# A change to a kernel

A Trainium2 kernel in raw Bass. Each change is traced through the code before it is run; then its result is given, and at the end why.

## The inputs

From the reference program:

~~~python
D_MODEL = 1024
BATCH = 1
SEQ = 1024
DEPTH = 2
N_A = max(1, DEPTH // 2)
N_B = DEPTH - N_A
D_CONV = D_MODEL
CONV_K = 3
N_HEADS = 16
HEAD_DIM = D_MODEL // N_HEADS
D_ATTN = N_HEADS * HEAD_DIM
Q_BLOCK = 128
EPS = 1e-6
DEPTH_2 = 1
CHUNK = 64
POOL_WINDOWS = (2, 4, 8, 16)
N_POOL_GROUPS = len(POOL_WINDOWS)
POOL_GROUP_DIM = D_MODEL // 8
POOL_DIM = N_POOL_GROUPS * POOL_GROUP_DIM
N_HEADS_2 = 8
HEAD_DIM_2 = D_MODEL // 16
V_HEAD_DIM = 2 * HEAD_DIM_2
QK_DIM = N_HEADS_2 * 2 * HEAD_DIM_2
V_DIM = N_HEADS_2 * V_HEAD_DIM
IN_DIM = POOL_DIM + 2 * QK_DIM + V_DIM
D_FF = 4 * D_MODEL
N_BRANCHES = 2
_drawn_inputs = setup_inputs
def setup_inputs(seed=0):
    out = dict(first_inputs(seed))
    for name, value in second_inputs(seed + 1).items():
        if name != "x":
            out[name + "_2"] = value
    return out
def setup_inputs(seed=0):
    import zlib
    import numpy as np
    out = dict(_drawn_inputs(seed))
    spreads = {}
    factors = {'a_mod_b': 3.24,
     'a_norm_g': 3.092,
     'kv_mod_b': 8.0,
     'kv_norm_g': 8.0,
     'b_mod_b': 7.354,
     'b_norm_g': 8.0,
     'g_k_2': 3.519,
     'g_sub_2': 2.973,
     'b_gate_2': 8.0,
     'pool_scale_2': 3.918}
    for name, (base, spread) in spreads.items():
        noise = np.random.default_rng([zlib.crc32(name.encode()), seed]).standard_normal(out[name].shape)
        drawn = base * np.exp(spread * noise) if base else spread * noise
        out[name] = __import__('jax').numpy.asarray(drawn.astype(out[name].dtype))
    for name, factor in factors.items():
        out[name] = (out[name] * factor).astype(out[name].dtype)
    return out
~~~

## The kernel

This version passes the check below. Parts that the changes do not touch are left out, as marked.

~~~python
from contextlib import ExitStack
import numpy as np
import concourse.bass as bass
from concourse import mybir
F32 = mybir.dt.float32
F32R = mybir.dt.float32r
ALU = mybir.AluOpType
ACT = mybir.ActivationFunctionType
AX_X = mybir.AxisListType.X
ds = bass.ds
P = 128
D = 1024
S = 1024
KT = D // P
ST = S // P
HALF = 512
DFF = 4 * D
FFQ = DFF // D
EPS = 1e-6
HD = 64
# ... lines 21 to 24 left out
C_QZ = C_KV + 2 * KT
C_BOUT = C_QZ + 2 * KT
C_POOL = C_BOUT + KT
C_GA = C_POOL + 4
C_GRP = C_GA + KT
C_GP = C_GRP + 1
C_QKV2 = C_GP + 2 * KT
C_AB = C_QKV2 + 3 * KT
C_WO = C_AB + KT
C_FF = C_WO + KT
N_CHUNKS = C_FF + FFQ * 2 * KT
N_MODS_A = 2 * KT
N_MODS = 8 * KT
MODS_J = (N_MODS - N_MODS_A) // KT
_V = {}
# ... lines 40 to 46 stand in the diff
K_ID, K_TRI, K_BD, K_DIST, K_LAM = 0, 128, 256, 384, 384 + S
NC_ = K_LAM + 4 * HD
POOL_W = (2, 4, 8, 16)
PADW = 16
# ... lines 51 to 57 stand in the diff
    USED[_name] = _at
    _at = tuple(x + y for x, y in zip(_at, _k))
_q = USED["qz"]
USED["qz"] = (_q[0] - 1, _q[1] + 1, _q[2])
FILL = {name: KT * n for n, name in enumerate(("a", "kv", "qz", "y", "mix", "ab", "ffn"))}
SCALED = {name: KT * n for n, name in enumerate(("a", "kv", "qz", "mix", "ffn"))}
class Links:
    def __init__(self, eng, sem):
        self.eng, self.sem, self.n = eng, sem, 0
        self.i = self.per = self.k = None
    def round(self, i, per):
        self.i, self.per, self.k = i, per, 0
# ... lines 70 to 73 left out
    def __call__(self, ins):
        ins.then_inc(self.sem, 1)
        if self.i is None:
# ... lines 77 to 83 left out
GROUPS = np.cumsum([len(range(0, t + 1, 4)) for t in range(ST)]).tolist()
# ... lines 85 to 90 left out
def block_kernel(nc, xt, cb, vecs, consts, mods, wst, out):
    with ExitStack() as ctx:
        def sem(name):
            return ctx.enter_context(nc.semaphore(name))
        at = [nc.sbuf_base]
        def place(name, cols, dt=F32, where=at):
            where[0] = (where[0] + 31) // 32 * 32
            t = nc.alloc_sbuf_tensor_at(name, [P, cols], dt, offset=where[0])
            where[0] += cols * 4
            assert where[0] <= nc.sbuf_usable_end, (name, where[0] - nc.sbuf_usable_end)
            return t
        X_AT = at[0]
        X = place("X", KT * S)
# ... lines 104 to 106 left out
        WH = [place(f"WH{i}", D, F32R) for i in range(2)]
        WL = [place(f"WL{i}", D, F32R) for i in range(2)]
# ... lines 109 to 113 left out
        IDF = place("IDF", P)
        IDR = place("IDR", P, F32R)
        TRIR = place("TRIR", P, F32R)
        ONES = place("ONES", P)
        SM = place("SM", 16)
        EPSC = place("EPSC", 1)
# ... lines 120 to 123 left out
        TMP = [place(f"TMP{i}", S + (0 if i in (2, 3) else PADW)) for i in range(5)]
# ... lines 125 to 130 left out
        GH = place("GH", KT * S, F32R)
        GL = place("GL", KT * S, F32R)
        r = [SCR0]
        KSH, KSL, VSH, VSL = (place(n, S, F32R, r) for n in ("KSH", "KSL", "VSH", "VSL"))
        VST = place("VST", S, F32, r)
        r = [SCR0]
        YPH = place("YPH", 4 * S, F32R, r)
        YPL = place("YPL", 4 * S, F32R, r)
        MXH = place("MXH", 4 * S, F32R, r)
        MXL = place("MXL", 4 * S, F32R, r)
        r = [ATT0]
        bQH, bQL = ([place(f"b{n}{i}", S, F32R, r) for i in range(2)] for n in ("QH", "QL"))
        bZS = [place(f"bZS{i}", S, F32, r) for i in range(2)]
        bKH, bKL, bVH, bVL = ([place(f"b{n}{i}", S, F32R, r) for i in range(2)] for n in ("KH", "KL", "VH", "VL"))
        bC = [place(f"bC{i}", S + 8, F32, r) for i in range(2)]
        bB = [place(f"bB{i}", S, F32, r) for i in range(4)]
# ... lines 147 to 151 left out
        STG = {name: [nc.alloc_sbuf_tensor_at(f"STG{name}{i}", [P, S], F32, offset=slots + 4 * S * n)
                      for i, n in enumerate(places)] for name, places in (("y", (6, 8, 10, 12)), ("ab", (0, 2, 4, 6)))}
        r = [ATT0]
        ATT = (ATT0 + 31) // 32 * 32
        dQH, dQL, dKH, dKL, dVH, dVL = ([place(f"d{n}{i}", S, F32R, r) for i in range(2)]
                                        for n in ("QH", "QL", "KH", "KL", "VH", "VL"))
        raw_at = [[ATT + (2 * n + i) * 4 * S for i in range(2)] for n in (1, 3, 5)]
        dQR, dKR, dVR = ([nc.alloc_sbuf_tensor_at(f"d{n}{i}", [P, S], F32, offset=a[i]) for i in range(2)]
                         for n, a in zip(("QR", "KR", "VR"), raw_at))
# ... lines 161 to 168 stand in the diff
        PAIR = [PS[:, p * S:(p + 1) * S] for p in range(4)]
        OSUM = (S + HALF, 2 * S + HALF)
        TB = 3 * S
        OB = 3 * S + HALF
        def scratch(name):
# ... lines 174 to 178 left out
        def turned_blocks(n):
            return PS[:, TB:TB + n * P].rearrange("p (k q) -> p k q", q=P)
        def row(t, i):
            return t[i] if isinstance(i, int) else t[ds(i, 1)].rearrange("a p c -> (a p) c")
        def kt(t, i):
            return t[:, i * S:(i + 1) * S] if isinstance(i, int) else t[:, ds(i * S, S)]
        def col(t, i):
            return t[:, i:i + 1] if isinstance(i, int) else t[:, ds(i, 1)]
        def vec(name, i=0):
            return col(VEC, i + _V[name])
# ... lines 189 to 198 left out
        free = [sem(f"free{p}") for p in range(3)]
        dve_link = sem("dve_link")
# ... lines 201 to 244 left out
        d_ld = sem("d_ld")
# ... lines 246 to 248 left out
        d_lo = sem("d_lo")
        d_rs = sem("d_rs")
        d_n = sem("d_n")
        d_v = sem("d_v")
        d_vt = sem("d_vt")
        d_hi = sem("d_hi")
# ... lines 255 to 260 stand in the diff
        d_atl = sem("d_atl")
        d_av = sem("d_av")
        d_o = sem("d_o")
        d_st = sem("d_st")
# ... lines 265 to 273 left out
        def _(sp):
# ... lines 275 to 278 left out
            sp.dma_start(VEC[:, :], vecs).then_inc(ld_c, 16)
            for g in range(4):
                sp.dma_start(X[:, 2 * g * S:2 * (g + 1) * S], xt[:, 2 * g * S:2 * (g + 1) * S]).then_inc(ld_x[g], 16)
                if g == 0:
                    sp.dma_start(IDF[:, :], consts[:, K_ID:K_ID + P]).then_inc(ld_c, 16)
                    sp.dma_start(T[0][:, 0:P], consts[:, K_TRI:K_TRI + P]).then_inc(ld_c, 16)
# ... lines 285 to 318 left out
            def operand_back(src, name):
                for k in range(KT - 2):
                    if k >= 4:
                        sp.wait_ge(f_lo, FILL[name] + k - 3)
                    sp.dma_start(STG[name][k % 4][:, :], src[k]).then_inc(back[k % 4], 16)
            def load_kv(j, par):
                for src, dst in ((k_hi, bKH), (k_lo, bKL), (v_hi, bVH), (v_lo, bVL)):
                    sp.dma_start(dst[par][:, :].bitcast(F32), row(src, j)).then_inc(b_ld, 16)
# ... lines 327 to 346 left out
            with sp.Fori(0, KT) as c:
                load_w(c + (C_BOUT + 2))
# ... lines 349 to 360 left out
                sp.wait_ge(free[(C_GP + 1) % 2], n + (USED["gp"][(C_GP + 1) % 2] + 1))
                sp.dma_start(row(m_p, n), T[2]).then_inc(gp_st, 16)
                sp.wait_ge(x_new, n + 1)
                sp.dma_start(row(x_d, n), kt(X, n)).then_inc(st_x, 16)
# ... lines 365 to 371 stand in the diff
                load_w(C_QKV2 + 2 + c)
            def store_outputs(j, par, norms):
                sp.wait_ge(d_n, norms)
                sp.dma_start(row(y_d, j), dOT[par][:, :]).then_inc(d_st, 16)
            def attention_d(j, par, first=False):
                load_w(3 * j + (C_QKV2 + 5))
                if not first:
                    store_outputs(j - 1, 1 - par, 3 * j + 2)
                load_w(3 * j + (C_QKV2 + 6))
                load_w(3 * j + (C_QKV2 + 7))
            attention_d(0, 0, first=True)
            with sp.Fori(0, (KT - 2) // 2) as i:
                for m in range(2):
                    attention_d(2 * i + (1 + m), 1 - m)
            sp.wait_ge(d_s, 2 * ST * (KT - 1))
            sp.wait_ge(d_st, 16 * (KT - 2) + 16)
            operand_back(y_d, "ab")
# ... lines 389 to 391 left out
            sp.wait_ge(f_lo, FILL["ab"] + KT)
            for n in range(KT):
# ... lines 394 to 397 left out
                load_w(C_AB + 2 + n)
# ... lines 399 to 402 left out
            with sp.Fori(0, KT // 2) as i:
                for m in range(2):
                    s = (C_FF + m) % 2
                    sp.wait_ge(free[s], i + (USED["ff"][s] + (2 * FFQ - 1) * KT // 2 + 1))
# ... lines 407 to 409 left out
        def _(pe):
            def mm3(dst0, lh, ll, RH, RL, k, start, stop):
                for l, rr, a, z in ((lh, RH, start, False), (lh, RL, False, False), (ll, RH, False, stop)):
                    for q in (0, HALF):
                        last = pe.matmul(PS[:, dst0 + q:dst0 + q + HALF], l, rr[:, k * S + q:k * S + q + HALF],
                                         start=a, stop=z)
                return last
            def step(c, slot, pair, RH, RL, k, nk=KT):
# ... lines 418 to 421 left out
                last = mm3(pair * S, WH[slot][:, b], WL[slot][:, b], RH, RL, k, k == 0, k == nk - 1)
                if k == nk - 1:
                    last.then_inc(chunk_done, 1)
# ... lines 425 to 449 left out
            def sum_squares(added, acc, dst=2 * S):
                pe.wait_ge(sq_added, added)
                for h in (0, HALF):
                    last = pe.matmul(PS[:, dst + h:dst + h + HALF], ONES[:, :], acc[:, h:h + HALF], start=True, stop=True)
                last.then_inc(ss, 1)
            pe.wait_ge(s_const, 1)
            for k in range(KT):
                pe.wait_ge(sq, k + 1)
                for h in (HALF, 0) if k == KT - 1 else (0, HALF):
                    last = pe.matmul(PS[:, 2 * S + h:2 * S + h + HALF], ONES[:, :], T[2 + k % 2][:, h:h + HALF],
                                     start=(k == 0), stop=(k == KT - 1))
                    if h:
                        last.then_inc(sq_added, 1)
                    elif k == KT - 1:
                        last.then_inc(ss, 1)
# ... lines 465 to 476 left out
            def kv_chunks(i, first=False):
                def turn_values():
                    pe.wait_ge(free[0], i + (u[0] + 1))
                    pe.wait_ge(free[2], i + u[2])
                    for t in range(ST):
                        b = slice(t * P, (t + 1) * P)
                        last = pe.transpose(PS[:, 2 * S + t * P:2 * S + (t + 1) * P], VST[:, b], IDF[:, :])
                    last.then_inc(kv_t, 1)
# ... lines 485 to 493 left out
            kv_chunks(0, first=True)
            with pe.Fori(1, KT) as i:
                kv_chunks(i)
            def score_parts(base, rows, q, n, QH, QL, KH, KL, open_bank=None):
# ... lines 498 to 505 stand in the diff
                if t == 1:
                    parts = [parts[i] for i in (0, 3, 4, 5, 1, 2)]
                for i, (kb, v, a) in enumerate(parts):
                    r = 1 if kb == t else 0
                    last = pe.matmul(PS[:, OB + (2 * n + r) * P:OB + (2 * n + 2) * P], v[:, kb * P:(kb + 1) * P],
                                     a[:, (2 * kb + r) * P:(2 * kb + 2) * P], start=(i == 0), stop=(i == len(parts) - 1))
                return last
# ... lines 513 to 519 left out
            def attention_b(j, par, fill=True, first=False):
                def turn(s, g):
# ... lines 522 to 526 left out
                    for n, kb in enumerate(blocks_of(s % ST, g)):
                        last = pe.transpose(PS[:, TB + n * P:TB + (n + 1) * P], bB[s % 4][:, kb * P:(kb + 1) * P], IDF[:, :])
                    last.then_inc(b_t, 1)
                def scores(s):
                    h, t = s // ST, s % ST
                    base = (1 + s % 2) * S
                    pe.wait_ge(free[1 + s % 2], ST * j + (u[1 + s % 2] + s // 2))
                    score_parts(base, slice(h * HD, (h + 1) * HD), slice(t * P, (t + 1) * P), (t + 1) * P,
# ... lines 535 to 591 left out
            for g in range(4):
# ... lines 593 to 598 left out
                last = mm3((g % 2) * S, WH[cg % 2][:, b], WL[cg % 2][:, b], MXH, MXL, g, True, True)
                last.then_inc(p_g if g < 3 else chunk_done, 1)
# ... lines 601 to 605 left out
            ud = USED["qkv2"]
            def group_sums(n):
                pe.wait_ge(d_sq, n)
                for h in (0, HALF):
                    last = pe.matmul(PS[:, h:h + HALF], dBD[:, :], dSQ[:, h:h + HALF], start=True, stop=True)
                last.then_inc(d_ss, 1)
            def turn_values(j, par):
                pe.wait_ge(d_v, j + 1)
                for t in range(ST):
                    b = slice(t * P, (t + 1) * P)
                    last = pe.transpose(PS[:, b], dVR[par][:, b], IDF[:, :])
                last.then_inc(d_vt, 1)
            def output_sums(n):
                pe.wait_ge(d_sq, n)
                for h, o in enumerate(OSUM):
                    last = pe.matmul(PS[:, o:o + HALF], ONES[:, :], dSQ[:, h * HALF:(h + 1) * HALF], start=True, stop=True)
                last.then_inc(d_ss, 1)
            pe.wait_ge(d_st, 16)
            for n in range(3):
                chunk(C_QKV2 + n, (C_QKV2 + n) % 2, 0, ud[0] + n)
                if n < 2:
                    group_sums(n + 1)
            def attention_d(j, par, fill=True, first=False):
                used = 3 * j + (ud[0] + 2)
                def turn(s, g):
                    if s < 0 and first or g >= len(GROUP_BLOCKS[s % ST]):
                        return
                    pe.wait_ge(d_a, ST * j + (s + 1))
                    if not (first and s == 0 and g == 0):
                        pe.wait_ge(d_atl, NG * j + (group_index(s) + g))
                    for n, kb in enumerate(blocks_of(s % ST, g)):
                        last = pe.transpose(PS[:, TB + n * P:TB + (n + 1) * P], dP0[s % 2][:, kb * P:(kb + 1) * P], IDF[:, :])
                    last.then_inc(d_t, 1)
# ... lines 639 to 652 stand in the diff
                    if not (first and s < 4):
                        pe.wait_ge(d_o, ST // 2 * j + (s + 1) // 2 - 2)
                    if s == 1:
                        pe.wait_ge(free[0], used + 1)
                    pe.wait_ge(d_atl, NG * j + group_index(s + 1))
# ... lines 658 to 660 left out
                def steps(n):
                    nonlocal k
                    for _ in range(n if fill else 0):
# ... lines 664 to 666 left out
                        step(3 * j + (C_QKV2 + 3 + c), (C_QKV2 + 3 * par + 3 + c) % 2, 0, HH, HL, k % KT)
                        k += 1
                pe.wait_ge(d_split, j + 1)
                for s in range(ST):
# ... lines 671 to 681 left out
                    if not fill and s >= 3:
                        next_chunk(C_AB, C_AB % 2, "ab", s - 3)
# ... lines 684 to 686 left out
                if fill:
                    return
                turn(ST - 1, 0)
                next_chunk(C_AB, C_AB % 2, "ab", ST - 3)
# ... lines 691 to 698 stand in the diff
                for m in range(2):
                    attention_d(2 * i + (1 + m), 1 - m)
            attention_d(KT - 1, 1, fill=False)
            next_chunk(C_AB, C_AB % 2, "ab", KT - 1)
            u = USED["ab"]
            pe.wait_ge(d_lo, KT)
            chunk(C_AB + 1, (C_AB + 1) % 2, 1, u[1])
            with pe.Fori(1, KT // 2) as i:
                for m in range(2):
                    chunk(2 * i + (C_AB + m), (C_AB + m) % 2, m, i + u[m])
            chunks("wo", C_WO, KT, GH, GL, operand=(g_lo, KT))
            sum_squares(5 * KT, T[1])
            u = USED["ff"]
# ... lines 712 to 725 left out
        def _(act):
            links = Links(act, act_link)
            def split_w(c, slot):
                act.wait_ge(ld_w, 16 * c + 16)
                if not (isinstance(c, int) and c == 0):
                    act.wait_ge(chunk_done, c)
                act.activation(WH[slot][:, :], WR0[:, :], ACT.Identity).then_inc(w_hi, 1)
            def root(dst, src, tmp):
                links(act.activation(tmp, src, ACT.Ln, bias=EPSC[:, 0:1], scale=1.0 / D))
                act.activation(dst, tmp, ACT.Exp, scale=-0.5).then_inc(rs, 1)
            def fill_hi(name, shift=None):
                for k in range(KT):
                    act.wait_ge(ftmp, SCALED[name] + k + 1)
                    kw = {} if shift is None else {"bias": col(MOD, shift + k)}
                    act.activation(kt(HH, k), T[2 + k % 2], ACT.Identity, **kw).then_inc(f_hi, 1)
                    if name == "a" and k == 0:
                        split_w1()
            def operand_hi(name, k, own):
# ... lines 744 to 746 left out
                src = STG[name][k % 4] if k < KT - 2 else own[k % 2]
                act.activation(kt(HH, k), src[:, :], ACT.Identity).then_inc(f_hi, 1)
            def split_w1():
                act.wait_ge(ld_w, 32)
                act.activation(WH[1][:, :], WR0[:, :], ACT.Identity).then_inc(w_hi, 1)
# ... lines 752 to 766 left out
            with act.Fori(0, KT) as j:
                act.wait_ge(chunk_done, 4 * j + 2)
                act.activation(T[2], PAIR[0], ACT.Identity).then_inc(free[0], 1)
# ... lines 770 to 777 left out
                act.activation(kt(GH, j), T[3], ACT.Identity).then_inc(g_hi, 1)
# ... lines 779 to 794 left out
            with act.Fori(0, KT) as i:
                act.wait_ge(chunk_done, 2 * i + (C_KV + 2))
                act.activation(VST[:, :], PAIR[0], ACT.Identity).then_inc(free[0], 1)
# ... lines 798 to 800 left out
                act.activation(VSH[:, :], PAIR[2], ACT.Identity).then_inc(kv_vh, 1)
                act.wait_ge(chunk_done, 2 * i + (C_KV + 3))
                act.wait_ge(st_k, 32 * i + 32)
                act.activation(KSH[:, :], PAIR[1], ACT.Identity).then_inc(kv_kh, 1)
# ... lines 805 to 808 left out
            act.activation(bQH[0][:, :], PAIR[0], ACT.Identity).then_inc(b_qh, 1)
# ... lines 810 to 812 left out
            def attention_b(j, par, fill=True, first=False):
                def turned(s, g):
# ... lines 815 to 820 left out
                    act.activation(at_blocks(ATH[s // 2 % 2], s % 2, bl[0], bl[-1] + 1), turned_blocks(len(bl)),
                                   ACT.Identity).then_inc(b_ath, 1)
                for s in range(2 * ST):
                    n = (s % ST + 1) * P
                    src = PS[:, (1 + s % 2) * S:(1 + s % 2) * S + n]
# ... lines 826 to 828 left out
                    act.activation(bC[s % 2][:, S - n:S], src, ACT.Sigmoid, scale=-HD ** -0.5).then_inc(b_c, 1)
                    turned(s - 3, 0)
                    act.activation(bB[s % 4][:, 0:n], src, ACT.Sigmoid, scale=HD ** -0.5).then_inc(free[1 + s % 2], 1)
# ... lines 832 to 836 left out
                    if fill and s == 5:
                        act.wait_ge(chunk_done, 2 * j + (C_QZ + 4))
                        act.activation(bQH[1 - par][:, :], PAIR[0], ACT.Identity).then_inc(b_qh, 1)
# ... lines 840 to 858 left out
            with act.Fori(0, KT // 2) as i:
                for m in range(2):
# ... lines 861 to 865 left out
                    act.activation(T[3], kt(X, 2 * i + m), ACT.Square, scale=vec("final_g", 2 * i + m)).then_inc(sq, 1)
# ... lines 867 to 869 left out
            act.activation(T[3], T[2], ACT.Exp, scale=-1.0).then_inc(ms2, 1)
# ... lines 871 to 873 left out
            act.activation(T[2], T[3], ACT.Exp, scale=-0.5).then_inc(rs, 1)
            fill_hi("mix")
            act.wait_ge(p_mx, 1)
            for g in range(4):
                c = C_POOL + g
                if g:
                    split_w(c + 1, (c + 1) % 2)
                act.wait_ge(chunk_done, c + 2)
                act.activation(TP, PAIR[c % 2], ACT.Identity).then_inc(free[c % 2], 1)
                act.wait_ge(p_mx, g + 2)
                act.activation(kt(MXH, g), T[3], ACT.Identity).then_inc(p_mh, 1)
            with act.Fori(0, KT // 2) as i:
                for m in range(2):
                    s = (C_GA + m) % 2
                    split_w(2 * i + (C_GA + m + 1), 1 - s)
                    act.wait_ge(chunk_done, 2 * i + (C_GA + m + 2))
                    act.activation(T[2], PAIR[s], ACT.Sigmoid, bias=vec("b_gate", 2 * i + (8 + m))).then_inc(free[s], 1)
                    act.wait_ge(ga_st, 32 * i + 16 * (m + 1))
            split_w(C_GRP + 1, (C_GRP + 1) % 2)
            for g in range(4):
# ... lines 894 to 897 left out
                act.activation(kt(YPH, g), PAIR[g % 2], ACT.Identity, scale=vec("pool_scale", g)).then_inc(p_yh, 1)
            s0, s1 = C_GP % 2, (C_GP + 1) % 2
            with act.Fori(0, KT) as n:
                split_w(2 * n + (C_GP + 1), s1)
                act.wait_ge(chunk_done, 2 * n + (C_GP + 2))
                act.activation(T[1], PAIR[s0], ACT.Sigmoid, bias=vec("b_gate", n)).then_inc(free[s0], 1)
                split_w(2 * n + (C_GP + 2), s0)
# ... lines 905 to 911 stand in the diff
                act.activation(raw[:, :], PAIR[0], ACT.Identity)
                if not (isinstance(n, int) and n == 1):
                    act.wait_ge(d_rs, n - 1)
                act.activation(dSQ[:, :], PAIR[0], ACT.Square).then_inc(d_sq, 1)
            def ln_d(n):
                act.wait_ge(d_ss, n)
                act.activation(dSQ[:, :], PAIR[0], ACT.Ln, bias=EPSC[:, 0:1], scale=1.0 / HD).then_inc(free[0], 1)
            def ln_outputs(n):
                act.wait_ge(d_ss, n)
                for h, o in enumerate(OSUM):
                    last = act.activation(dSQ[:, h * HALF:(h + 1) * HALF], PS[:, o:o + HALF], ACT.Ln,
                                          bias=EPSC[:, 0:1], scale=1.0 / P)
                last.then_inc(d_lo, 1)
            def exp_d(n, sem, count):
                act.wait_ge(sem, count)
                if not (isinstance(n, int) and n == 1):
                    act.wait_ge(d_n, n - 1)
                act.activation(dRS[:, :], dSQ[:, :], ACT.Exp, scale=-0.5).then_inc(d_rs, 1)
            def hi_d(dst, src, n):
                act.wait_ge(d_n, n)
                act.activation(dst[:, :], src[:, :], ACT.Identity).then_inc(d_hi, 1)
            def stage_values(c, par):
                act.wait_ge(chunk_done, c + 2)
                act.activation(dVR[par][:, :], PAIR[0], ACT.Identity).then_inc(d_v, 1)
            act.wait_ge(d_lam, 3)
            for n, (hi, raw) in enumerate(((dQH[0], dQR[0]), (dKH[0], dKR[0]))):
                split_w(C_QKV2 + n + 1, (C_QKV2 + n + 1) % 2)
                squares_d(C_QKV2 + n, raw, n + 1)
                ln_d(n + 1)
                exp_d(n + 1, free[0], ud[0] + n + 1)
                hi_d(hi, raw, n + 1)
            split_w(C_QKV2 + 3, (C_QKV2 + 3) % 2)
            stage_values(C_QKV2 + 2, 0)
            def attention_d(j, par, fill=True, first=False):
                used = 3 * j + (ud[0] + 2)
                nxt = 1 - par
                def turned(s, g):
# ... lines 949 to 954 left out
                    act.activation(at_blocks(ATH[s // 2 % 2], s % 2, bl[0], bl[-1] + 1), turned_blocks(len(bl)),
                                   ACT.Identity).then_inc(d_ath, 1)
                for s in range(ST):
                    if fill and s == 5:
                        hi_d(dQH[nxt], dQR[nxt], 3 * j + 3)
                    if fill and s == 7:
                        hi_d(dKH[nxt], dKR[nxt], 3 * j + 4)
# ... lines 962 to 964 left out
                        turned(s - 1, 1)
                    if s == 2 and not first:
                        ln_outputs(3 * j + 2)
                    if fill and s in (4, 6):
# ... lines 969 to 978 stand in the diff
                        act.wait_ge(d_vt, j + 1)
                        act.activation(dVH[par][:, :], PAIR[0], ACT.Identity).then_inc(d_hi, 1)
                        if fill:
                            split_w(3 * j + (C_QKV2 + 4), (C_QKV2 + 3 * par + 4) % 2)
                        if not first:
                            act.wait_ge(d_o, ST // 2 * j)
                            act.wait_ge(d_rs, 3 * j + 1)
                            act.activation(dSQ[:, :], dOT[nxt][:, :], ACT.Square).then_inc(d_sq, 1)
                    if s == 2 and not first:
                        exp_d(3 * j + 2, d_lo, j)
                    if not fill:
                        if s >= 2:
                            operand_hi("ab", s - 2, dOT)
                        if s == ST - 1:
                            operand_hi("ab", KT - 2, dOT)
                        continue
                    if s == 3:
                        squares_d(3 * j + (C_QKV2 + 3), dQR[nxt], 3 * j + 3)
                        split_w(3 * j + (C_QKV2 + 5), (C_QKV2 + 3 * par + 5) % 2)
                    if s == 4:
                        exp_d(3 * j + 3, free[0], used + 2)
                    if s == 5:
                        squares_d(3 * j + (C_QKV2 + 4), dKR[nxt], 3 * j + 4)
                        split_w(3 * j + (C_QKV2 + 6), (C_QKV2 + 3 * par + 6) % 2)
                    if s == 6:
                        exp_d(3 * j + 4, free[0], used + 3)
                    if s == 7:
                        stage_values(3 * j + (C_QKV2 + 5), nxt)
# ... lines 1007 to 1021 left out
            for n in range(KT):
# ... lines 1023 to 1025 left out
                act.activation(kt(GH, n), T[2 + n % 2], ACT.Identity).then_inc(g_hi, 1)
# ... lines 1027 to 1032 left out
            with act.Fori(0, FFQ) as q:
                with act.Fori(0, KT // 2) as i:
                    for m in range(2):
# ... lines 1036 to 1040 left out
                        act.activation(kt(GH, 2 * i + m), T[2 + m], ACT.Identity).then_inc(g_hi, 1)
# ... lines 1042 to 1045 left out
        def _(dve):
            links = Links(dve, dve_link)
# ... lines 1048 to 1053 left out
            def add_square(n, acc, src):
# ... lines 1055 to 1057 left out
                dve.tensor_tensor(acc, acc, src, ALU.add).then_inc(sq_added, 1)
            def fill_lo(name, n_rs, scale, shift=None, before=None):
                for k in range(KT + 1):
                    if k < KT:
# ... lines 1062 to 1067 left out
                        mul_mul(T[2 + k % 2], kt(X, k), scale(k), T[0]).then_inc(ftmp, 1)
# ... lines 1069 to 1078 left out
            def operand_lo(name, k, own):
                dve.wait_ge(f_hi, FILL[name] + k + 1)
                src = STG[name][k % 4] if k < KT - 2 else own[k % 2]
                low(kt(HL, k), src[:, :], kt(HH, k)).then_inc(f_lo, 1)
# ... lines 1083 to 1093 left out
            dve.memset(SM[:, :], 0.0).then_inc(s_const, 1)
            dve.wait_ge(s_sig, 1)
            dve.tensor_tensor(CB, CB, TP, ALU.mult).then_inc(s_sc, 1)
            dve.wait_ge(s_sc, 1)
            def modulation(dst, weights):
                dve.tensor_tensor_reduce(out=weights, in0=weights, in1=CB, scale=1.0, scalar=0.0, op0=ALU.mult, op1=ALU.add,
                                         accum_out=dst).then_inc(mod_done, 1)
# ... lines 1101 to 1105 left out
            links(dve.tensor_scalar(GS8[:, :], vec("gsub"), 1.0 - LAMBDA_INIT, None, ALU.mult))
# ... lines 1107 to 1120 left out
            with dve.Fori(0, KT) as j:
# ... lines 1122 to 1125 left out
                dve.tensor_tensor(TP, PAIR[1], T[2], ALU.mult).then_inc(free[1], 1)
# ... lines 1127 to 1132 left out
                dve.tensor_tensor(T[3], PAIR[0], T[3], ALU.mult).then_inc(free[0], 1)
# ... lines 1134 to 1137 left out
                dve.tensor_tensor(T[2], PAIR[1], T[2], ALU.mult).then_inc(free[1], 1)
                dve.wait_ge(free[0], 2 * j + 3)
                dve.wait_ge(free[1], 2 * j + 3)
                dve.tensor_tensor(T[3], T[3], T[2], ALU.mult).then_inc(ain_y, 1)
# ... lines 1142 to 1147 left out
            def new_residual(name, base, gate, added):
                links(dve.memset(T[1], 0.0))
                with dve.Fori(0, KT // 2) as i:
                    for m in range(2):
                        s = (base + m) % 2
                        dve.wait_ge(chunk_done, 2 * i + (base + m + 2))
                        x = kt(X, 2 * i + m)
                        if gate is None:
                            dve.tensor_tensor(x, PAIR[s], x, ALU.add).then_inc(free[s], 1)
# ... lines 1157 to 1174 left out
            def gate(j, par):
                pair = 1 if isinstance(j, int) and j == 0 else 0
                dve.wait_ge(b_sg, j + 1)
                dve.tensor_tensor(bZS[par][:, :], PAIR[pair], bZS[par][:, :], ALU.mult).then_inc(free[pair], 1)
# ... lines 1179 to 1181 left out
            def attention_b(j, par, fill=True, first=False):
# ... lines 1183 to 1189 left out
                def outputs(s):
# ... lines 1191 to 1193 left out
                    rows, b = slice(h * HD, (h + 1) * HD), slice((t - 1) * P, (t + 1) * P)
# ... lines 1195 to 1197 left out
                    dve.tensor_tensor(y, PS[rows, o:o + 2 * P], y, ALU.mult).then_inc(b_o, 1)
                for s in range(2 * ST):
# ... lines 1200 to 1202 left out
                    dve.tensor_tensor_scan(c[:, ::-1], c[:, ::-1], c[:, ::-1], 1.0, ALU.mult, ALU.bypass).then_inc(b_scan, 1)
# ... lines 1204 to 1228 left out
            with dve.Fori(0, KT // 2) as i:
                for m in range(2):
                    s = (C_BOUT + m) % 2
                    dve.wait_ge(chunk_done, 2 * i + (C_BOUT + m + 2))
# ... lines 1233 to 1238 left out
            dve.tensor_tensor(T[3], PAIR[3], T[3], ALU.mult).then_inc(ms2, 1)
            dve.wait_ge(rs, 3)
            links(dve.tensor_tensor(T[0], T[1], T[2], ALU.mult))
            links(dve.tensor_tensor(COEF[:, 3 * KT:4 * KT], VEC[:, _V["final_g"]:_V["final_g"] + KT],
                                    VEC[:, _V["mix_g"]:_V["mix_g"] + KT], ALU.mult))
            dve.memset(TMP[4][:, 0:PADW], 0.0).then_inc(p_mx, 1)
            fill_lo("mix", 3, lambda k: col(COEF, 3 * KT + k))
            for k in range(KT):
                mul_mul(kt(X, k), kt(X, k), vec("final_g", k), T[1]).then_inc(x_new, 1)
            links(dve.memset(TMP[0][:, 0:PADW], 0.0))
            links(dve.memset(TMP[1][:, 0:PADW], 0.0))
            for g, w in enumerate(POOL_W):
# ... lines 1251 to 1253 left out
                while sh < w:
                    dst = TMP[1] if cur is not TMP[1] else TMP[0]
                    links(dve.tensor_tensor(dst[:, PADW:], cur[:, PADW:], cur[:, PADW - sh:PADW - sh + S], ALU.add))
                    cur, sh = dst, 2 * sh
                e = _V["edge"] + PADW * g
                links(dve.tensor_tensor(cur[:, PADW:2 * PADW], cur[:, PADW:2 * PADW], VEC[:, e:e + PADW], ALU.mult))
                dve.scalar_tensor_tensor(out=T[3], in0=cur[:, PADW:], scalar=1.0 / w, in1=TP,
                                         op0=ALU.mult, op1=ALU.subtract).then_inc(p_mx, 1)
                dve.wait_ge(p_mh, g + 1)
                low(kt(MXL, g), T[3], kt(MXH, g)).then_inc(p_ml, 1)
            for g in range(4):
                dve.wait_ge(p_yh, g + 1)
                dve.scalar_tensor_tensor(out=kt(YPL, g), in0=PAIR[g % 2], scalar=vec("pool_scale", g),
                                         in1=kt(YPH, g).bitcast(F32), op0=ALU.mult, op1=ALU.subtract).then_inc(p_yl, 1)
            s0, s1 = C_GP % 2, (C_GP + 1) % 2
            with dve.Fori(0, KT) as n:
                dve.wait_ge(free[s0], n + (USED["gp"][s0] + 1))
# ... lines 1271 to 1277 stand in the diff
            dve.reduce_sum(SM[:, 9:10], dSQ[:, HD:2 * HD], AX_X).then_inc(d_lam, 1)
            dve.wait_ge(d_lam, 2)
            links(mul_add(NLAM[:, :], SM[:, 10:11], -1.0, SM[:, 11:12]))
            dve.tensor_scalar(NLAM[:, :], NLAM[:, :], -LAMBDA_INIT, None, ALU.add).then_inc(d_lam, 1)
            def norm_d(raw, gain, n):
                dve.wait_ge(d_rs, n)
                mul_mul(raw[:, :], raw[:, :], gain, dRS[:, :]).then_inc(d_n, 1)
# ... lines 1285 to 1297 stand in the diff
                def turned(s, g):
                    if s < 0 and first or g >= len(GROUP_BLOCKS[s % ST]):
                        return
                    bl = blocks_of(s % ST, g)
# ... lines 1302 to 1304 left out
                def outputs(s):
# ... lines 1306 to 1308 left out
                    t = s % ST
                    dve.wait_ge(d_av, ST // 2 * j + (s + 1) // 2)
                    if s == 1 and not first:
                        dve.wait_ge(d_st, 16 * j)
# ... lines 1313 to 1334 stand in the diff
                    mul_add(dP0[s % 2][:, 0:n], dP0[s % 2][:, 0:n], SM[:, 6:7], dP1[:, 0:n]).then_inc(d_a, 1)
                    if late:
                        turned(s - 1, 1)
                    outputs(s - 1)
# ... lines 1339 to 1341 left out
                    if s == 2 and not first:
                        norm_d(dOT[nxt], GS8[:, 0:1], 3 * j + 2)
                    if not fill:
                        if s >= 2:
                            operand_lo("ab", s - 2, dOT)
                        if s == ST - 1:
                            operand_lo("ab", KT - 2, dOT)
                        continue
                    if s == 4:
                        norm_d(dQR[nxt], GQ8[:, 0:1], 3 * j + 3)
                    if s == 6:
                        norm_d(dKR[nxt], vec("gk"), 3 * j + 4)
                if not fill:
                    turned(ST - 1, 0)
                    turned(ST - 1, 1)
                    outputs(ST - 1)
                    norm_d(dOT[par], GS8[:, 0:1], 3 * KT)
# ... lines 1359 to 1365 stand in the diff
            attention_d(KT - 1, 1, fill=False)
            for n in range(KT):
                s = n % 2
                gate, part = T[n % 2], T[2 + n % 2]
                dve.wait_ge(chunk_done, C_AB + n + 2)
                dve.wait_ge(ab_ld[n % 2], 32 * (n // 2 + 1))
                dve.tensor_tensor(gate, PAIR[s], gate, ALU.mult).then_inc(free[s], 1)
                dve.wait_ge(free[s], USED["ab"][s] + n // 2 + 1)
                dve.tensor_tensor(part, part, gate, ALU.add).then_inc(ab_m, 1)
# ... lines 1375 to 1377 left out
            new_residual("wo", C_WO, None, 4 * KT)
            fill_lo("ffn", 4, lambda k: vec("ffn_g", k))
            with dve.Fori(0, FFQ) as q:
                with dve.Fori(0, KT // 2) as i:
                    for m in range(2):
                        s = (C_FF + m) % 2
                        dve.wait_ge(ff_r, 2 * i + KT * q + (m + 1))
                        dve.scalar_tensor_tensor(out=T[2 + m], in0=PAIR[s], scalar=0.0, in1=T[m],
                                                 op0=ALU.max, op1=ALU.mult).then_inc(free[s], 1)
                        dve.wait_ge(g_hi, 2 * i + KT * q + (2 * KT + m + 1))
                        low(kt(GL, 2 * i + m), T[2 + m], kt(GH, 2 * i + m)).then_inc(g_lo, 1)
                with dve.Fori(0, KT // 2) as i:
                    for m in range(2):
# ... lines 1391 to 1393 left out
                        dve.tensor_tensor(x, PAIR[s], x, ALU.add).then_inc(free[s], 1)
        @block.gpsimd
        def _(pool):
            def split_w(c, slot):
                pool.wait_ge(w_hi, c + 1)
                pool.tensor_tensor(WL[slot][:, :], WR0[:, :], WH[slot][:, :].bitcast(F32), ALU.subtract).then_inc(w_lo, 1)
            last = C_QZ + 3
            with pool.Fori(0, last // 2) as i:
                for m in range(2):
                    split_w(2 * i + m, m)
            split_w(last - 1, (last - 1) % 2)
            u = USED["qz"]
            def attention_b(j, fill):
                for s in range(2 * ST):
# ... lines 1408 to 1411 left out
                    pool.tensor_tensor(b, b, bC[s % 2][:, S - n + 1:S + 1], ALU.mult).then_inc(b_a, 1)
                    if fill and s == 1:
                        split_w(2 * j + (C_QZ + 3), 1)
                    if fill and s == 9:
                        split_w(2 * j + (C_QZ + 4), 0)
# ... lines 1417 to 1428 stand in the diff
    a[:, :, :k // P] = w.reshape(k // P, P, n // P, P).transpose(2, 1, 0, 3)
    return a.reshape(n // P, P, D)
def _columns(v):
    return np.asarray(v).reshape(-1, P).T
def kernel(**inputs):
    import concourse.bacc as _bacc
    from concourse.bass_utils import run_bass_kernel_spmd as _run
    f = {k: np.asarray(v) for k, v in inputs.items()}
    ain, kv, qz = _chunks(f["a_w_in"][0]), _chunks(f["w_kv"]), _chunks(f["b_w_qz"][0])
    win, gate = _chunks(f["w_in_2"][0]), _chunks(f["w_gate_2"][0])
    grp = np.zeros((1, P, D), np.float32)
# ... lines 1440 to 1459 left out
    parts += [np.zeros((P, D), np.float32)] * 2
    assert len(parts) == N_CHUNKS + 2
    wst = np.stack(parts)
    mods = np.concatenate([f["a_mod_w"][0], f["kv_mod_w"], f["b_mod_w"][0]], axis=1).T.reshape(N_MODS, P, D)
    cb = np.broadcast_to(f["c"], (P, D))
    edge = np.ones((4, PADW), np.float32)
    for g, w in enumerate(POOL_W):
        edge[g, :w] = w / np.arange(1, w + 1)
    two = lambda v: np.concatenate([v, v])
    cols = {
        "mod_b": np.concatenate([f["a_mod_b"][0], f["kv_mod_b"], f["b_mod_b"][0]]),
        "a_g": f["a_norm_g"], "kv_g": f["kv_norm_g"], "b_g": f["b_norm_g"], "conv": f["a_conv_w"][0],
        "final_g": f["final_norm_g"], "mix_g": f["g_mix_2"], "pool_scale": f["pool_scale_2"],
        "gq": two(f["g_q_2"][0]), "gk": two(f["g_k_2"][0]), "gsub": f["g_sub_2"], "b_gate": f["b_gate_2"],
        "ffn_g": f["g_ffn_2"],
    }
    vecs = np.zeros((P, NV), np.float32)
# ... lines 1477 to 1483 stand in the diff
    consts = np.zeros((P, NC_), np.float32)
    consts[:, K_ID:K_ID + P] = np.eye(P)
    consts[:, K_TRI:K_TRI + P] = np.where(k >= q, -BIG, 0.0)
    consts[:, K_BD:K_BD + P] = q // HD == k // HD
    consts[:, K_DIST:K_DIST + S] = np.where(np.floor_divide(rel, 64) <= q // 64, -np.abs(q - rel), -BIG)
    consts[:, K_LAM:] = f["lambda_qk_2"].reshape(1, 4 * HD)
    xt = f["x"][0].T.reshape(KT, P, S).transpose(1, 0, 2).reshape(P, KT * S)
    nc = _bacc.Bacc("TRN2", target_bir_lowering=False, num_devices=1)
    arrays = {n: np.ascontiguousarray(a, np.float32) for n, a in
              (("xt", xt), ("cb", cb), ("vecs", vecs), ("consts", consts), ("mods", mods), ("wst", wst))}
# ... lines 1494 to 1498 left out
~~~

## The check

Each version is built for the chip and then run in the instruction-level simulator with its race detector on. The run must end, and the outputs must be finite and agree with the reference within bounds. A version can fail by a data race, a semaphore race, a deadlock, NaN or inf, wrong values, a read of memory that it has not written, or a refusal by the build. The simulator fills memory that was never written with NaN and refuses most reads of bytes that still belong to an earlier tile.

## Change 1, to the kernel above

~~~diff
--- before.py
+++ after.py
@@ -40,7 +40,7 @@
 _n = 0
 for _name, _w in (("mod_b", 64), ("a_g", 8), ("kv_g", 8), ("b_g", 8), ("conv", 24),
                   ("final_g", 8), ("mix_g", 8), ("pool_scale", 4), ("gq", 1), ("gk", 1),
-                  ("gsub", 1), ("b_gate", 16), ("ffn_g", 8), ("slope", 8), ("edge", 64)):
+                  ("gsub", 1), ("b_gate", 16), ("ffn_g", 8), ("edge", 64)):
     _V[_name] = _n
     _n += _w
 NV = _n
@@ -51,7 +51,7 @@
 LAMBDA_INIT = 0.2
 _USES = (("ain", 16, 16, 0), ("aout", 4, 4, 0), ("kv", 8, 8, 8), ("qz", 15, 65, 64),
          ("bout", 4, 4, 0), ("pool", 2, 2, 0), ("ga", 4, 4, 0), ("gp", 8, 8, 0),
-         ("qkv2", 24, 64, 64), ("ab", 4, 4, 0), ("wo", 4, 4, 0), ("ff", 32, 32, 0))
+         ("qkv2", 24, 64, 0), ("ab", 4, 4, 0), ("wo", 4, 4, 0), ("ff", 32, 32, 0))
 USED = {}
 _at = (1, 1, 1)
 for _name, *_k in _USES:
@@ -161,8 +161,7 @@
         dSQ, dRS, dP1 = (place("d" + n, S, F32, r) for n in ("SQ", "RS", "P1"))
         dOT = [place(f"dOT{i}", S, F32, r) for i in range(2)]
         dP0 = [place(f"dP0{i}", S, F32, r) for i in range(2)]
-        dDIST = place("dDIST", S, F32R, r)
-        dSL = [IDR, TRIR]
+        dBIAS = [place(f"dBIAS{i}", S, F32, r) for i in range(2)]
         r = [MOD_AT]
         dBD = place("dBD", P, F32, r)
         PS = ctx.enter_context(nc.psum_tensor("PS", [P, 8 * HALF], F32))
@@ -255,6 +254,9 @@
         d_split = sem("d_split")
         d_s = sem("d_s")
         d_max = sem("d_max")
+        d_dist = sem("d_dist")
+        d_bias = sem("d_bias")
+        d_exp = sem("d_exp")
         d_a = sem("d_a")
         d_t = sem("d_t")
         d_ath = sem("d_ath")
@@ -365,7 +367,7 @@
             sp.wait_ge(gp_st, 16 * KT)
             sp.wait_ge(ga_st, 16 * KT)
             sp.wait_ge(st_x, 2 * KT * 16)
-            sp.dma_start(dP1[:, :], consts[:, K_DIST:K_DIST + S]).then_inc(d_ld, 16)
+            sp.dma_start(dBIAS[1][:, :], consts[:, K_DIST:K_DIST + S]).then_inc(d_dist, 16)
             sp.dma_start(dRS[:, 0:4 * HD], consts[:, K_LAM:K_LAM + 4 * HD]).then_inc(d_ld, 16)
             sp.dma_start(dBD[:, :], consts[:, K_BD:K_BD + P]).then_inc(d_st, 16)
             for c in range(3):
@@ -498,8 +500,9 @@
                 for l, rr, a in ((QH, KH, True), (QH, KL, False), (QL, KH, False)):
                     for c0 in range(0, n, HALF):
                         w = min(HALF, n - c0)
-                        pe.matmul(PS[:, base + c0:base + c0 + w], l[rows, q], rr[rows, c0:c0 + w], start=a,
-                                  stop=(l is QL and open_bank is not None and c0 != open_bank))
+                        last = pe.matmul(PS[:, base + c0:base + c0 + w], l[rows, q], rr[rows, c0:c0 + w], start=a,
+                                         stop=(l is QL and c0 != open_bank))
+                return last
             def value_sum(t, n, VH, VL):
                 h, l = ATH[n], ATL[n]
                 parts = [(kb, v, a) for kb in (0, t, *range(1, t)) for v, a in ((VH, h), (VH, l), (VL, h))]
@@ -639,14 +642,16 @@
                 def scores(s, m):
                     n = (s + 1) * P
                     base = (1 + m) * S
-                    pe.wait_ge(free[1 + m], ST * j + (ud[1 + m] + s))
+                    if m == 0:
+                        pe.wait_ge(free[1], ST * j + (ud[1] + s))
+                        if s == 4 and not first:
+                            pe.wait_ge(d_lo, j)
+                    elif first and s == 0:
+                        pe.wait_ge(free[2], ud[2])
+                    else:
+                        pe.wait_ge(d_max, ST * j + s)
                     score_parts(base, slice(m * HD, (m + 1) * HD), slice(s * P, (s + 1) * P), n,
-                                dQH[par], dQL[par], dKH[par], dKL[par])
-                    for c0 in range(0, n, HALF):
-                        w = min(HALF, n - c0)
-                        last = pe.matmul(PS[:, base + c0:base + c0 + w], dSL[par][:, :], dDIST[:, S - n + c0:S - n + c0 + w],
-                                         start=False, stop=True)
-                    last.then_inc(d_s, 1)
+                                dQH[par], dQL[par], dKH[par], dKL[par]).then_inc(d_s, 1)
                 def values(s):
                     if s % 2 == 0 or s < 0 and first:
                         return
@@ -691,8 +696,7 @@
                 turn(ST - 1, 1)
                 next_chunk(C_AB, C_AB % 2, "ab", ST - 2)
                 values(ST - 1)
-                for m in (1, 2):
-                    pe.wait_ge(free[m], ud[m] + ST * KT)
+                pe.wait_ge(d_max, ST * KT)
                 output_sums(3 * KT)
             attention_d(0, 0, first=True)
             with pe.Fori(0, (KT - 2) // 2) as i:
@@ -905,7 +909,6 @@
                 act.wait_ge(free[s1], n + (USED["gp"][s1] + 1))
             act.wait_ge(d_lam, 1)
             act.activation(SM[:, 10:12], SM[:, 8:10], ACT.Exp).then_inc(d_lam, 1)
-            act.activation(dDIST[:, :], dP1[:, :], ACT.Identity)
             ud = USED["qkv2"]
             def squares_d(c, raw, n):
                 act.wait_ge(chunk_done, c + 2)
@@ -969,10 +972,10 @@
                         ln_d(3 * j + (3 if s == 4 else 4))
                     w = (s + 1) * P
                     act.wait_ge(d_max, ST * j + (s + 1))
-                    act.activation(dP0[s % 2][:, 0:w], PS[:, S:S + w], ACT.Exp, bias=SM[:, 2:3],
-                                   accum_out=SM[:, 4:5]).then_inc(free[1], 1)
-                    act.activation(dP1[:, 0:w], PS[:, 2 * S:2 * S + w], ACT.Exp, bias=SM[:, 3:4],
-                                   accum_out=SM[:, 5:6]).then_inc(free[2], 1)
+                    act.activation(dP0[s % 2][:, 0:w], dP0[s % 2][:, 0:w], ACT.Exp, bias=SM[:, 2:3], scale=-1.0,
+                                   accum_out=SM[:, 4:5])
+                    act.activation(dP1[:, 0:w], dP1[:, 0:w], ACT.Exp, bias=SM[:, 3:4], scale=-1.0,
+                                   accum_out=SM[:, 5:6]).then_inc(d_exp, 1)
                     if late:
                         turned(s - 1, 1)
                     if s == 0:
@@ -1271,7 +1274,7 @@
                 dve.wait_ge(chunk_done, 2 * n + (C_GP + 3))
                 dve.tensor_tensor(T[2], PAIR[s1], T[1], ALU.mult).then_inc(free[s1], 1)
                 dve.wait_ge(gp_st, 16 * n + 16)
-            dve.wait_ge(d_ld, 32)
+            dve.wait_ge(d_ld, 16)
             links(dve.tensor_tensor(dSQ[:, 0:HD], dRS[:, 0:HD], dRS[:, HD:2 * HD], ALU.mult))
             links(dve.tensor_tensor(dSQ[:, HD:2 * HD], dRS[:, 2 * HD:3 * HD], dRS[:, 3 * HD:4 * HD], ALU.mult))
             dve.reduce_sum(SM[:, 8:9], dSQ[:, 0:HD], AX_X)
@@ -1285,13 +1288,13 @@
             def lo_d(dst, raw, hi, n):
                 dve.wait_ge(d_hi, n)
                 return low(dst[:, :], raw[:, :], hi[:, :])
-            def slope(j, par):
-                dve.tensor_scalar(dSL[par][:, :], IDF[:, :], vec("slope", j), None, ALU.mult).then_inc(d_split, 1)
+            def negated(dst, src, bias, least):
+                return dve.tensor_tensor_reduce(out=dst, in0=src, in1=bias, scale=-1.0, scalar=3.0e38, op0=ALU.add,
+                                                op1=ALU.min, accum_out=least)
             norm_d(dQR[0], GQ8[:, 0:1], 1)
             lo_d(dQL[0], dQR[0], dQH[0], 1)
             norm_d(dKR[0], vec("gk"), 2)
-            lo_d(dKL[0], dKR[0], dKH[0], 2)
-            slope(0, 0)
+            lo_d(dKL[0], dKR[0], dKH[0], 2).then_inc(d_split, 1)
             ud = USED["qkv2"]
             def attention_d(j, par, fill=True, first=False):
                 nxt = 1 - par
@@ -1313,22 +1316,24 @@
                     dve.tensor_copy(dOT[par if s >= 0 else nxt][:, (t - 1) * P:(t + 1) * P], PS[:, o:o + 2 * P]).then_inc(d_o, 1)
                 for s in range(ST):
                     n = (s + 1) * P
-                    dve.wait_ge(d_s, 2 * ST * j + (2 * s + 1))
-                    dve.reduce_max(SM[:, 0:1], PS[:, S:S + n], AX_X)
                     dve.wait_ge(d_s, 2 * ST * j + (2 * s + 2))
-                    links(dve.reduce_max(SM[:, 1:2], PS[:, 2 * S:2 * S + n], AX_X))
-                    dve.tensor_scalar(SM[:, 2:4], SM[:, 0:2], -1.0, None, ALU.mult).then_inc(d_max, 1)
+                    if s == 0:
+                        dve.wait_ge(d_bias, j + 1)
+                    if not (first and s == 0):
+                        dve.wait_ge(d_a, ST * j + s)
+                    dve.memset(SM[:, 12:13], 0.0)
+                    bias = dBIAS[par][:, S - n:S]
+                    negated(dP0[s % 2][:, 0:n], PS[:, S:S + n], bias, SM[:, 2:3]).then_inc(free[1], 1)
+                    negated(dP1[:, 0:n], PS[:, 2 * S:2 * S + n], bias, SM[:, 3:4]).then_inc(d_max, 1)
                     turned(s - 1, 0)
                     if fill and s == 5:
                         lo_d(dQL[nxt], dQR[nxt], dQH[nxt], 3 * j + 4)
                     if fill and s == 7:
-                        lo_d(dKL[nxt], dKR[nxt], dKH[nxt], 3 * j + 5)
-                        slope(j + 1, nxt)
+                        lo_d(dKL[nxt], dKR[nxt], dKH[nxt], 3 * j + 5).then_inc(d_split, 1)
                     late = s in (5, 7)
                     if not late:
                         turned(s - 1, 1)
-                    dve.wait_ge(free[1], ST * j + (ud[1] + s + 1))
-                    dve.wait_ge(free[2], ST * j + (ud[2] + s + 1))
+                    dve.wait_ge(d_exp, ST * j + (s + 1))
                     links(dve.reciprocal(SM[:, 6:8], SM[:, 4:6]))
                     links(dve.tensor_scalar(SM[:, 8:9], SM[:, 7:8], NLAM[:, 0:1], None, ALU.mult))
                     links(dve.tensor_scalar(dP1[:, 0:n], dP1[:, 0:n], SM[:, 8:9], None, ALU.mult))
@@ -1359,7 +1364,7 @@
                     operand_lo("ab", KT - 1, dOT)
             attention_d(0, 0, first=True)
             with dve.Fori(0, (KT - 2) // 2) as i:
-                links.round(i, 2 * 4 * ST)
+                links.round(i, 2 * 3 * ST)
                 for m in range(2):
                     attention_d(2 * i + (1 + m), 1 - m)
             links.end((KT - 2) // 2)
@@ -1417,12 +1422,31 @@
             with pool.Fori(0, KT - 1) as j:
                 attention_b(j, True)
             attention_b(KT - 1, False)
-            first, last = C_BOUT + 1, N_CHUNKS + 2
-            with pool.Fori(0, (last - first) // 2) as i:
+            def splits(first, last):
+                with pool.Fori(0, (last - first) // 2) as i:
+                    for m in range(2):
+                        split_w(2 * i + (first + m), (first + m) % 2)
+                if (last - first) % 2:
+                    split_w(last - 1, (last - 1) % 2)
+            def halve_bias(par):
+                pool.tensor_scalar(dBIAS[par][:, :], dBIAS[1 - par][:, :], 0.5, None, ALU.mult).then_inc(d_bias, 1)
+            splits(C_BOUT + 1, C_QKV2 + 2)
+            pool.wait_ge(d_dist, 16)
+            halve_bias(0)
+            splits(C_QKV2 + 2, C_QKV2 + 4)
+            def attention_d(j, par):
+                split_w(3 * j + (C_QKV2 + 4), (C_QKV2 + 3 * par + 4) % 2)
+                if not (isinstance(j, int) and j == 0):
+                    pool.wait_ge(d_max, ST * j)
+                pool.wait_ge(d_bias, j + 1)
+                split_w(3 * j + (C_QKV2 + 5), (C_QKV2 + 3 * par + 5) % 2)
+                halve_bias(1 - par)
+                split_w(3 * j + (C_QKV2 + 6), (C_QKV2 + 3 * par + 6) % 2)
+            attention_d(0, 0)
+            with pool.Fori(0, (KT - 2) // 2) as i:
                 for m in range(2):
-                    split_w(2 * i + (first + m), (first + m) % 2)
-            if (last - first) % 2:
-                split_w(last - 1, (last - 1) % 2)
+                    attention_d(2 * i + (1 + m), 1 - m)
+            splits(C_AB + 1, N_CHUNKS + 2)
 def _chunks(w):
     k, n = w.shape
     a = np.zeros((n // P, P, KT, P), w.dtype)
@@ -1477,7 +1501,6 @@
     for name, v in cols.items():
         v = _columns(v)
         vecs[:, _V[name]:_V[name] + v.shape[1]] = v
-    vecs[:, _V["slope"]:_V["slope"] + KT] = 2.0 ** -np.arange(1.0, KT + 1)
     vecs[:, _V["edge"]:_V["edge"] + 4 * PADW] = edge.reshape(-1)
     q, k = np.arange(P)[:, None], np.arange(P)[None, :]
     rel = np.arange(S)[None, :] - (S - P)
~~~

### Trace

**Step 1. Hunks in order.**
- `_V`: "slope" goes, so NV is 8 columns smaller.
- `_USES`: the qkv2 third count goes 64 → 0 (free[2]).
- Buffers: dDIST (4096 B) and the dSL alias of IDR/TRIR go; two dBIAS of 4096 B come.
- Semaphores d_dist, d_bias, d_exp are new.
- SP: the distance table goes to dBIAS[1] on d_dist, no longer to dP1 on d_ld.
- score_parts: `stop` moves to the QL matmuls, and `last` is returned.
- PE scores: new waits, and the bias matmul is gone.
- PE tail: `d_max` replaces two free waits.
- ACT: the dDIST copy goes; exp works in place on dP0/dP1 with scale -1 and increments d_exp.
- DVE: d_ld 32 → 16; `slope` goes; `negated` reads the PSUM scores; d_exp is waited on.
- `links.round` goes from 4 to 3 per step.
- Pool: split schedule re-cut, with halve_bias between.
- Host: the slope fill goes.

**Step 2. Arithmetic.** `negated` forms -(score + bias) with a running min from 3.0e38, so SM[:,2:3] is -max. ACT computes exp(-1·out + SM[:,2:3]) = exp(score + bias - max), the old softmax. This reading puts `scale` after op0; the Trainium skill does not say how that instruction orders them. The printed `modulation` use has scale 1.0 and cannot decide it. This stays a risk, with no line against it. In0 is PSUM and in1 SBUF, so the PSUM page's limit of one PSUM tensor input holds. 3.0e38 fits fp32.

**Step 3. Slopes.** `halve_bias(0)` gives dBIAS[0] = table/2 for head 0. Pool attention_d(0,0) makes dBIAS[1] = table/4 for head 1, and attention_d(6,0) makes dBIAS[1] = table/256 for head 7. Old slopes were 2^-(j+1), the same. The slice `dBIAS[par][:, S - n:S]` matches the old dDIST columns.

**Step 4. Can pool overwrite a bias still being read?** At pool head j the target dBIAS[1-par] was last read in DVE head j-1. `pool.wait_ge(d_max, ST * j)` covers all eight steps of it. At j=0 the target holds the raw table, whose only reader was halve_bias(0), and `pool.wait_ge(d_bias, j + 1)` requires 1. That wait also meets the GPSIMD page's rule on consecutive Pool instructions. DVE at s=0 waits for d_bias j+1, reached exactly by the halving for its head.

**Step 5. Split coverage.** Pool runs C_BOUT+1..C_QKV2+1, then +2, +3, then 3j+4..3j+6 for j=0..6, ending at +24 = C_AB, then C_AB+1 on. Nothing is skipped. Slots: (3·par+4)%2 equals (3j+4)%2 for j ≡ par.

**Step 6. Does the pool wait deadlock?** Pool head j splits 3j+4, then waits for head j-1's d_max. Head j-1's PE steps use chunks 3j..3j+2, already split. Halving for head j+1 waits on the w_hi for chunk 3j+5, which ACT writes at s=3 of head j; DVE needs the result only at s=0 of head j+1. For head 0, SP issues the table DMA before `load_w(C_QKV2+2+c)`, so d_dist does not depend on later pool splits. No cycle.

**Step 7. PSUM reuse.** scores(s,0) waits for free[1] at ST*j+ud[1]+s, meaning step s-1's first `negated` is done; 64 increments keep the count for `ab`. scores(s,1) waits for d_max ST*j+s, the second `negated` of s-1. In head 0 at s=0 it waits for ud[2]. No printed D step increments free[2] any more, matching the 0.

**Step 8. OSUM banks.** ln_outputs on ACT reads the upper halves of PAIR 1 and 2. Formerly free[1] came from ACT after that read; now it comes from DVE. Can scores overwrite them? The upper halves are first written at s=4 (n=640), where `pe.wait_ge(d_lo, j)` stands, and ln_outputs has made d_lo = j by then. Does that wait hang? In the old version scores(3,0) needed ACT's exp(2), which follows ln_outputs at s==2, so output_sums was already ahead of it in PE order. output_sums itself waits for d_sq, raised in ACT's s=0 of head j after d_max ST*j+1, so head j-1's reads are done. At the tail, d_max = 64 covers both `negated` of the last step, given DVE's strict FIFO and later completion.

**Step 9. dP0, dP1, SM reuse.** DVE now overwrites dP0[s%2] at step s; its old reader is PE turn(s-2). DVE ran turned(s-2, …) in iteration s-1 before this; its wait lines are left out, yet it consumes turned blocks that follow those transposes, via ACT's d_ath. At s=1 the reader is step 7 of the previous head, handled by turned(-1) at s=0. dP1 and SM[:,2:6] are guarded by `dve.wait_ge(d_a, ST * j + s)`, which follows d_exp for step s-1. ACT reads after d_max; DVE reads after d_exp. The unincremented first exp precedes the second in ACT's FIFO, the idiom `squares_d` already uses with `raw`. SM[:,12:13] is inside 16 columns.

**Step 10. Counts.** Links per step were reduce_max, reciprocal and two scalings, 4; now 3, so 2·3·ST is right. d_split is still one per head, on the dKL `low`. d_ld receives only the lambda DMA, 16. `c0 != open_bank` with None is true, so stop falls on QL; an integer open_bank behaves as before.

**Step 11. Space and first writers.** D buffers are 21 slots of 4096 B from ATT0; lines 125-130 and 147-151 are left out, so neither the limit nor an overlap with ATH/ATL can be shown. The table DMA stands behind gp_st, ga_st and st_x. After head 7, dBIAS has no reader but DVE, which has finished.

**Step 12. Weighing.** No printed line leaves an access unordered or a count wrong. The riskiest new access is PE writing the upper score banks after DVE, not ACT, frees them; `pe.wait_ge(d_lo, j)` closes it. Remaining doubts are the scale order and unseen placement. The forecast is a pass.

Verdict before the run: it passes the check (chance of passing: 82 in 100).

### Result

The version passed the check.

## Why change 1 passed

A near version failed with a data race:

~~~text
RaceCondition: Single-core race (core 0)
WRITE(dP1_138) without proper synchronization with prior op READ(dP1_138) which is DVE instruction #837, but this WRITE is only synchronized with DVE instructions through #836.
[cut]
~~~

From that version to this one:

~~~diff
--- before.py
+++ after.py
@@ -1320,4 +1320,6 @@
                     if s == 0:
                         dve.wait_ge(d_bias, j + 1)
+                    if not (first and s == 0):
+                        dve.wait_ge(d_a, ST * j + s)
                     dve.memset(SM[:, 12:13], 0.0)
                     bias = dBIAS[par][:, S - n:S]
~~~

The change makes DVE itself write dP1 at the start of each step, through `negated(dP1[:, 0:n], ...)`. The last printed read of dP1 in the previous step is `mul_add(dP0[s % 2][:, 0:n], ..., dP1[:, 0:n]).then_inc(d_a, 1)`. Only `dve.wait_ge(d_a, ST * j + s)` orders the two: ST*j+s such increments exist before step s, and head 0 step 0 has no earlier one.

The near version lacks exactly those two lines. Its message reports a WRITE of dP1 against the READ by DVE #837, synchronized only through #836. Likely the WRITE is the second `negated`, #837 the `mul_add`, and #836 the linked `tensor_scalar` that scales dP1. The printed waits before `negated` on d_s and d_bias lead to PE scores and pool halvings, and those do not stand behind that `mul_add`.

The rule comes from the message: issue order on DVE is not counted as synchronization. Same-engine waits are often required, because the engines' pipelines are deep. The VectorE page measures only read-after-write on the chip, so harm from this write-after-read there is not run. In the kernel before the change ACT wrote dP1 with its exponential, behind `act.wait_ge(d_max, ST * j + (s + 1))`; DVE wrote only the later scaling.

The trace in hindsight. Step 9 decided it: it names dP1 and closes it with `dve.wait_ge(d_a, ST * j + s)`, the very line whose absence raced. Recounted: 3 links per step, chunks ending at +24, 21 slots, table/256 for head 7, d_max 64 at the tail. Step 12 ranks PE's upper score banks as riskiest, while the near run broke at dP1. Step 2's doubt about `scale` order is settled for the simulator by the correct values, step 11's placement likewise by the build and run. Steps 8 and 9 lean on left-out PE and DVE lines for the place of `output_sums` and the waits in `turned`.

To carry over. When a buffer's writer moves onto DVE and DVE is also the engine that last reads it, check that a wait that shows that last read complete, or an explicit drain, stands before the new write; issue order on DVE does not satisfy the race detector.
